# A change to a kernel

A Trainium2 kernel in Tile. Each change is traced through the code before it is run; then its result is given, and at the end why.

## The inputs

From the reference program:

~~~python
D_MODEL = 1024
BATCH = 1
SEQ = 1024
DEPTH = 2
N_BRANCH = 4
BRANCH_W = D_MODEL // 4
FOURIER_GROUPS = 4
FOURIER_GW = BRANCH_W // FOURIER_GROUPS
CONV_WIDTH = 31
CONV_PAD = CONV_WIDTH // 2
LN_EPS = 1e-5
HEAD_DIM = 64
HEADS_PER_GROUP = BRANCH_W // HEAD_DIM
DILATED_CFG = ((128, 1), (512, 4), (2048, 16))
N_ATT_GROUPS = len(DILATED_CFG)
ATT_QKV_W = N_ATT_GROUPS * HEADS_PER_GROUP * HEAD_DIM
ROPE_THETA = 10000.0
NEG_BIG = -1e30
POOL_SIZES = (2, 4, 8, 16)
POOL_GROUPS = len(POOL_SIZES)
POOL_GW = BRANCH_W // POOL_GROUPS
NORM_EPS = 1e-6
IN_A = BRANCH_W
IN_B = 2 * BRANCH_W
IN_C = 3 * ATT_QKV_W
IN_D = BRANCH_W
IN_VALUE = IN_A + IN_B + IN_C + IN_D
D_IN = IN_VALUE + N_BRANCH * BRANCH_W
SPLIT_POINTS = (IN_A, IN_A + IN_B, IN_A + IN_B + IN_C, IN_VALUE)
kernel_name = "hybrid_parallel_gated_mixer_encoder"
_drawn_inputs = setup_inputs
def setup_inputs(seed: int = 0) -> dict:
    key = jax.random.key(seed)
    ks = jax.random.split(key, 16)
    f32 = jnp.float32
    def nrm(k, shape, fan_in):
        return jax.random.normal(k, shape, f32) * (fan_in ** -0.5)
    return {
        "x": jax.random.normal(ks[0], (BATCH, SEQ, D_MODEL), f32),
        "norm_g": 1.0 + 0.05 * jax.random.normal(ks[1], (DEPTH, D_MODEL), f32),
        "w_in": nrm(ks[2], (DEPTH, D_MODEL, D_IN), D_MODEL),
        "w_fourier": nrm(ks[3], (DEPTH, BRANCH_W, BRANCH_W), BRANCH_W),
        "conv_w": nrm(ks[4], (DEPTH, CONV_WIDTH, BRANCH_W), CONV_WIDTH),
        "conv_b": 0.02 * jax.random.normal(ks[5], (DEPTH, BRANCH_W), f32),
        "conv_ln_g": 1.0 + 0.05 * jax.random.normal(ks[6], (DEPTH, BRANCH_W), f32),
        "conv_ln_b": 0.02 * jax.random.normal(ks[7], (DEPTH, BRANCH_W), f32),
        "w_pw": nrm(ks[8], (DEPTH, BRANCH_W, BRANCH_W), BRANCH_W),
        "w_pool": nrm(ks[9], (DEPTH, POOL_GROUPS, POOL_GW, POOL_GW), POOL_GW),
        "pool_scale": 1.0 + 0.1 * jax.random.normal(ks[10], (DEPTH, BRANCH_W), f32),
        "w_branch": nrm(ks[11], (DEPTH, N_BRANCH, BRANCH_W, D_MODEL), BRANCH_W),
        "w_gate": nrm(ks[12], (DEPTH, N_BRANCH, D_MODEL, D_MODEL), D_MODEL),
        "b_gate": 0.1 * jax.random.normal(ks[13], (DEPTH, N_BRANCH, D_MODEL), f32),
        "w_out": nrm(ks[14], (DEPTH, D_MODEL, D_MODEL), D_MODEL),
        "final_g": 1.0 + 0.05 * jax.random.normal(ks[15], (D_MODEL,), f32),
    }
def setup_inputs(seed=0):
    import zlib
    import numpy as np
    out = dict(_drawn_inputs(seed))
    spreads = {}
    factors = {'conv_b': 5.53, 'conv_ln_g': 3.534, 'conv_ln_b': 8.0, 'b_gate': 2.677}
    for name, (base, spread) in spreads.items():
        noise = np.random.default_rng([zlib.crc32(name.encode()), seed]).standard_normal(out[name].shape)
        drawn = base * np.exp(spread * noise) if base else spread * noise
        out[name] = __import__('jax').numpy.asarray(drawn.astype(out[name].dtype))
    for name, factor in factors.items():
        out[name] = (out[name] * factor).astype(out[name].dtype)
    return out
~~~

## The kernel

This version passes the check below. Parts that the changes do not touch are left out, as marked.

~~~python
from contextlib import ExitStack, contextmanager
import numpy as np
import concourse.bass as bass
import concourse.tile as tile
from concourse import mybir
from concourse._compat import with_exitstack
F32 = mybir.dt.float32
F32R = mybir.dt.float32r
AF = mybir.ActivationFunctionType
ALU = mybir.AluOpType
P = 128
S = 1024
H = 512
KC = 8
DEPTH = 2
TAPS = 31
# ... lines 17 to 23 stand in the diff
K_ID, K_M, K_M2, K_BC, K_BS, K_ED, K_IS, K_SG, K_O1, K_O2, K_N = (
    0, 128, 384, 512, 640, 768, 800, 802, 804, 806, 808)
class Net:
    def __init__(self, ctx, tc, a):
        self.tc, self.nc, self.a = tc, tc.nc, a
        pool = lambda name, bufs, **k: ctx.enter_context(tc.tile_pool(name=name, bufs=bufs, **k))
        self.cst = pool("cst", 1)
        self.wp = pool("wp", 3)
        self.sp = pool("sp", 1)
        self.tp = pool("tp", NT)
        self.sm = pool("sm", 4)
        self.ps = pool("ps", 4, space=bass.MemoryType.PSUM)
        self.dr = pool("dr", 1, space=bass.MemoryType.DRAM)
        self.lanes = {}
    def start(self, lane, gen):
        self.lanes.setdefault(lane, []).append(gen)
    def step(self, lane):
        q = self.lanes[lane]
        while q:
            try:
                next(q[0])
                return
            except StopIteration:
                q.pop(0)
# ... lines 48 to 53 stand in the diff
    def slot(self, name, dt=F32, w=S, tag="A"):
        shape, bufs = {"H": (S, NH), "M": (S, NM), "A": (SLOTW, NA)}[tag]
        return self.sp.tile([P, shape], dt, tag=tag, name=name, bufs=bufs)[:, :w]
    @contextmanager
    def later(self, n):
        self.tc.cur_priority += n
        yield
        self.tc.cur_priority -= n
    def half_pair(self, name, tag):
        t = self.slot(name, F32R, tag=tag)
        return t[:, 0:H], t[:, H:S]
    def t2(self, name, dt=F32):
        return self.tp.tile([P, H], dt, tag="t", name=name)
    def mm(self, name):
        return self.ps.tile([P, H], F32, tag="mm", name=name)
    def aux(self, name):
        return self.ps.tile([P, H], F32, tag="aux", name=name)
    def split(self, hi, lo, src):
        self.nc.scalar.activation(out=hi, in_=src, func=AF.Copy)
        self.nc.vector.tensor_tensor(out=lo, in0=src, in1=hi.bitcast(F32), op=ALU.subtract)
    def load_unit(self, src, kc=KC, n=P, tag="w", rb=2, b=3):
        raw = self.wp.tile([P, kc, n], F32, tag=tag + "r", name=tag + "r", bufs=rb)
        hi = self.wp.tile([P, kc, n], F32R, tag=tag + "h", name=tag + "h", bufs=b)
        lo = self.wp.tile([P, kc, n], F32R, tag=tag + "l", name=tag + "l", bufs=b)
        with self.tc.high_priority(offset=AHEAD):
            self.nc.sync.dma_start(out=raw, in_=src)
            self.split(hi, lo, raw)
        return hi, lo
    def passes(self, ps, pairs, main=False):
        n = len(pairs)
        for i, ((wh, wl), (xh, xl)) in enumerate(pairs):
            mm = self.nc.tensor.matmul
# ... lines 86 to 108 stand in the diff
    def tok_stat(self, chunks, ones, name):
        ps = self.aux(name)
        for j in range(4):
            for i, ch in enumerate(chunks):
                self.nc.tensor.matmul(ps[:, 2 * j:2 * j + 2], ch[:, j * P:(j + 1) * P], ones,
                                      start=(i == 0), stop=(i == len(chunks) - 1))
        return ps[:, 0:8].rearrange("p (j t) -> p j t", t=2)[:, :, 0]
    def rstd(self, var, eps, name):
        nc = self.nc
        t = self.sm.tile([P, 4], F32, tag="r1", name="t_" + name)
        nc.vector.tensor_scalar(out=t, in0=var, scalar1=eps, scalar2=None, op0=ALU.add)
        s = self.sm.tile([P, 4], F32, tag="r2", name="s_" + name)
        nc.scalar.activation(out=s, in_=t, func=AF.Sqrt)
        y = self.sm.tile([P, 4], F32, tag="r3", name="y_" + name)
        nc.vector.reciprocal(out=y, in_=s)
        e = self.sm.tile([P, 4], F32, tag="r4", name="e_" + name)
        nc.vector.tensor_tensor(out=e, in0=y, in1=y, op=ALU.mult)
        nc.vector.tensor_tensor(out=e, in0=e, in1=t, op=ALU.mult)
        nc.vector.tensor_scalar(out=e, in0=e, scalar1=-0.5, scalar2=1.5, op0=ALU.mult, op1=ALU.add)
        nc.vector.tensor_tensor(out=y, in0=y, in1=e, op=ALU.mult)
        return y
    def spread(self, st, name):
        ps = self.aux(name)
        for j in range(4):
            self.nc.tensor.transpose(ps[:, j * P:(j + 1) * P], st[:, j:j + 1].to_broadcast([P, P]), self.ident)
        return ps
    def sq_acc(self, acc, x, first):
        nc = self.nc
        if first:
            nc.scalar.activation(out=acc, in_=x, func=AF.Square)
        else:
            q = self.t2("sq")
            nc.scalar.activation(out=q, in_=x, func=AF.Square)
# ... lines 142 to 152 stand in the diff
            nc.vector.scalar_tensor_tensor(out=t, in0=xs[k], scalar=gcol(k), in1=r, op0=ALU.mult, op1=ALU.mult)
            emit(k, t)
    def new_h(self):
        return [[None, None] for _ in range(KC)]
    def h_emit(self, h, hf):
        def emit(k, t):
            h[k][hf] = self.half_pair(f"h{k}_{hf}", "H")
            self.split(*h[k][hf], t)
        return emit
    def first_norm(self):
        nc = self.nc
        self.h = self.new_h()
        for hf in range(2):
            xs = []
            acc = self.t2("acc")
            for k in range(KC):
# ... lines 169 to 178 stand in the diff
    def half_unit(self, w, hf, evac):
        ps = self.mm("z")
        self.gemm(ps, w, self.h, hf)
        evac(hf, ps)
    def in_unit(self, l, u, evac):
        w = self.load_unit(self.a["w_in"][l, u])
        for hf in range(2):
            self.half_unit(w, hf, evac)
    def first_units(self, l, units):
        ws = [self.load_unit(self.a["w_in"][l, u]) for u, _ in units]
        for hf in range(2):
            if hf == 1:
                self.finish("norm")
            for w, (_, evac) in zip(ws, units):
                self.half_unit(w, hf, evac)
    def perm_dst(self, ap, g, hf):
        if g == 0:
            return ap[:, hf * H:hf * H + H]
        r = 4 if g == 1 else 16
        n = H // r
        return ap.rearrange("p (r n) -> p r n", r=r)[:, :, hf * n:(hf + 1) * n]
    def perm_src(self, ap, g):
        if g == 0:
            return ap
        return ap.rearrange("p (n r) -> p r n", r=4 if g == 1 else 16)
    def rope_unit(self, l, u, g, cos, sin, name):
        nc = self.nc
        hi, lo = self.slot(name + "h", F32R), self.slot(name + "l", F32R)
        def evac(hf, ps):
            sl = slice(hf * H, hf * H + H)
            r = self.t2("rot")
            for b in (0, 64):
                nc.scalar.activation(out=r[b:b + 32], in_=ps[b + 32:b + 64], func=AF.Copy)
                nc.scalar.activation(out=r[b + 32:b + 64], in_=ps[b:b + 32], func=AF.Copy)
            t = self.t2("rt")
            nc.vector.tensor_tensor(out=t, in0=ps, in1=cos[:, sl], op=ALU.mult)
            nc.vector.tensor_tensor(out=r, in0=r, in1=sin[:, sl], op=ALU.mult)
            nc.vector.tensor_tensor(out=t, in0=t, in1=r, op=ALU.add)
            self.split(self.perm_dst(hi, g, hf), self.perm_dst(lo, g, hf), self.perm_src(t, g))
        self.in_unit(l, u, evac)
        return hi, lo
    def v_unit(self, l, u, g):
        vt = self.slot("vt", tag="M")
        def evac(hf, ps):
            self.nc.scalar.activation(out=self.perm_dst(vt, g, hf), in_=self.perm_src(ps, g), func=AF.Copy)
        self.in_unit(l, u, evac)
        return vt
    def v_tiles(self, vt, g, where):
        nc = self.nc
        L = (1024, 256, 64)[g]
# ... lines 229 to 231 left out
        else:
            for base in range(0, S, L):
                edge += [base, base + L - 64]
                full += list(range(base + 64, base + L - 64, P))
        for offs, rows, nm in ((full, P, "vf"), (edge, 64, "ve")):
            if not offs:
                continue
            hi, lo = self.slot(nm + "h", F32R, tag="M"), self.slot(nm + "l", F32R, tag="M")
            for b in range(0, len(offs), 4):
                part = offs[b:b + 4]
                ps = self.aux("vtr")
                for i, o in enumerate(part):
                    nc.tensor.transpose(ps[:rows, i * P:(i + 1) * P], vt[:, o:o + rows], self.ident)
                    cs = slice((b + i) * P, (b + i + 1) * P)
                    where[o] = (hi[:rows, cs], lo[:rows, cs], rows)
                cs = slice(b * P, (b + len(part)) * P)
                self.split(hi[:rows, cs], lo[:rows, cs], ps[:rows, :len(part) * P])
                yield
    def att_group(self, l, hp, g, cos, sin, done):
# ... lines 251 to 257 stand in the diff
        yield from self.v_tiles(vt, g, v)
        o = self.slot(f"o{g}")
        st = self.sm.tile([P, 8, 4], F32, tag="st", name=f"st{g}", bufs=4)
        L = (1024, 256, 64)[g]
        def window(t):
            q0 = t * P
            if g == 2:
                return q0, [q0], self.mask2
            base = q0 // L * L
            a, b = max(base, q0 - 64), min(base + L, q0 + 192)
# ... lines 268 to 351 stand in the diff
        sc = self.dr.tile([S, 4], F32, name=f"sc_{l}_{hp}_{g}")
        if g == 1:
            dst = sc.rearrange("(j p r) c -> p r j c", p=P, r=4)
            for r in range(4):
                nc.sync.dma_start(out=dst[:, r], in_=st[:, 2 * r:2 * r + 2])
        else:
            dst = sc.rearrange("(n t two) c -> two n t c", t=8, two=2)
            for two in range(2):
                nc.sync.dma_start(out=dst[two], in_=st[64 * two:64 * two + 64])
        nat = self.sm.tile([P, 8, 4], F32, tag="nat", name=f"nat{g}", bufs=4)
        nc.sync.dma_start(out=nat, in_=sc.rearrange("(t p) c -> p t c", p=P))
# ... lines 363 to 370 stand in the diff
        m = sm("m")
        nc.vector.tensor_tensor(out=m, in0=ms[0], in1=ms[1], op=ALU.max)
        nc.vector.tensor_tensor(out=m, in0=m, in1=ms[2], op=ALU.max)
        es = []
        for g in range(3):
            e = sm(f"e{g}")
            nc.vector.tensor_tensor(out=e, in0=ms[g], in1=m, op=ALU.subtract)
            nc.scalar.activation(out=e, in_=e, func=AF.Exp)
            es.append(e)
        z, t = sm("z"), sm("t")
        nc.vector.tensor_tensor(out=z, in0=ds[0], in1=es[0], op=ALU.mult)
        for g in (1, 2):
            nc.vector.tensor_tensor(out=t, in0=ds[g], in1=es[g], op=ALU.mult)
            nc.vector.tensor_tensor(out=z, in0=z, in1=t, op=ALU.add)
        nc.vector.reciprocal(out=z, in_=z)
        fx = []
        for g in range(3):
            nc.vector.tensor_tensor(out=es[g], in0=es[g], in1=z, op=ALU.mult)
            f = self.slot("fx").rearrange("p (t h c) -> p t h c", t=8, h=2)
# ... lines 390 to 397 stand in the diff
                ps = self.aux("fb")
                for j in range(4):
                    nc.tensor.transpose(ps[:, j * P:(j + 1) * P], fx[g][:, 4 * hf + j], self.ident)
                og = groups[g][0][:, sl]
                nc.vector.tensor_tensor(out=og, in0=og, in1=ps, op=ALU.mult)
                if g:
                    nc.vector.tensor_tensor(out=out[:, sl], in0=out[:, sl], in1=og, op=ALU.add)
                yield
        out_to.append(out)
    def gate_evac(self, gp):
        nc = self.nc
        def evac(hf, ps):
            sl = slice(hf * H, hf * H + H)
            sg = self.t2("sg")
            nc.scalar.activation(out=sg, in_=ps, func=AF.Sigmoid)
            nc.vector.tensor_tensor(out=gp[:, sl], in0=ps, in1=sg, op=ALU.mult)
        return evac
    def gate_path(self, l, n, c):
        gp = self.slot(f"gp{n}{c}")
        self.in_unit(l, U_GP + 2 * n + c, self.gate_evac(gp))
        return gp
    def to_gated(self, ys):
        out = []
        for c in range(2):
            out.append([])
            for hf in range(2):
                g = self.half_pair("g", "A")
                self.split(*g, ys[c][:, hf * H:hf * H + H])
                out[c].append(g)
        return out
# ... lines 428 to 436 left out
    def pool_windows(self, c, up):
        nc = self.nc
        def add(src, d0, d1, lo, hi, r, nm):
# ... lines 440 to 442 left out
        al, up_r = slice(0, P), slice(64, P)
        s2 = add(up, -1, 0, 1, 1039, al, "s2")
        if c == 0:
            fin = [(s2, slice(0, 64)), (add(s2, -1, 1, 2, 1038, up_r, "s4"), up_r)]
        else:
            s4 = add(s2, -1, 1, 2, 1038, al, "s4")
            s8 = add(s4, -2, 2, 4, 1036, al, "s8")
            fin = [(s8, slice(0, 64)), (add(s8, -4, 4, 8, 1032, up_r, "s16"), up_r)]
        for s, r in fin:
            for e, lo in ((0, 8), (8, S)):
                ed = self.c[r, K_ED + 16 * c + e:K_ED + 16 * c + e + 8]
                nc.vector.tensor_tensor(out=s[r, lo:lo + 8], in0=s[r, lo:lo + 8], in1=ed, op=ALU.mult)
            nc.vector.scalar_tensor_tensor(out=up[r, 8:8 + S], in0=s[r, 8:8 + S], scalar=self.c[r, K_IS + c:K_IS + c + 1],
                                           in1=up[r, 8:8 + S], op0=ALU.mult, op1=ALU.subtract)
    def pool_mix(self, l, ups, gps, park):
        nc = self.nc
        for c, up in enumerate(ups):
            w = self.load_unit(self.a["w_pool"][l, c:c + 1].rearrange("k p n -> p k n"), kc=1, tag="b", rb=2, b=3)
            for hf in range(2):
# ... lines 462 to 468 stand in the diff
                nc.vector.scalar_tensor_tensor(out=t, in0=ps, scalar=self.p(l, C_PS + c), in1=gps[c][:, sl],
                                               op0=ALU.mult, op1=ALU.mult)
                nc.sync.dma_start(out=park[c, :, sl], in_=t)
    def pool(self, l):
        park = self.dr.tile([2, P, S], F32, name=f"park{l}")
        ups = [self.slot(f"up{c}", w=SLOTW) for c in range(2)]
        gps = [self.slot(f"gp3{c}") for c in range(2)]
        units = [(U_D + c, self.pool_evac(c, ups[c])) for c in range(2)]
        units += [(U_GP + 6 + c, self.gate_evac(gps[c])) for c in range(2)]
        self.first_units(l, units[:3])
        self.in_unit(l, *units[3])
        self.start("pool", self.pool_mix(l, ups, gps, park))
        return park
    def pool_gated(self, park):
        out = []
        for c in range(2):
            out.append([])
            for hf in range(2):
                t = self.t2("unpark")
                self.nc.sync.dma_start(out=t, in_=park[c, :, hf * H:hf * H + H])
                g = self.half_pair("g", "A")
                self.split(*g, t)
                out[c].append(g)
        return out
    def fourier_in(self, l, c):
        nc = self.nc
        uv = self.sm.tile([P, 2], F32, tag=f"uv{c}", name=f"uv{c}", bufs=2)
        held, out = [], []
        def evac(hf, ps):
# ... lines 498 to 503 left out
            for op in (ALU.add, ALU.subtract):
# ... lines 505 to 508 left out
                self.split(*x, u)
                out.append(x)
                if op == ALU.add:
                    j = self.t2("uj")
                    alt = lambda x: x.rearrange("p (a b) -> p a b", b=2)
                    nc.vector.tensor_tensor_reduce(out=alt(j), in0=alt(u), in1=self.sgn, scale=1.0, scalar=0.0,
                                                   op0=ALU.mult, op1=ALU.add, accum_out=uv[:, 1:2])
            nc.scalar.activation(out=uv[:, 0:1], in_=b[:, 0:1], func=AF.Copy)
            nc.vector.tensor_tensor(out=uv[:, 1:2], in0=uv[:, 1:2], in1=b[:, 0:1], op=ALU.add)
        self.in_unit(l, U_A + c, evac)
        return out + [uv]
    def fourier_pq(self, l, us, res):
        nc = self.nc
        wf = self.t2("wf").rearrange("p (c o) -> p c o", c=2)
        nc.sync.dma_start(out=wf, in_=self.a["w_fourier"][l])
        gc, gch, gcl = self.slot("gc"), self.slot("gch", F32R), self.slot("gcl", F32R)
        for c in range(2):
            ps = self.aux("gcp")
            for i, col in enumerate((K_BC, K_BS)):
# ... lines 528 to 535 stand in the diff
            for i in range(2):
                xs = slice(j * P, j * P + P)
                pairs = []
                for c in range(2):
                    gs = slice(c * H + i * 256, c * H + i * 256 + 256)
                    pairs.append(((us[c][i][0][:, xs], us[c][i][1][:, xs]), (gch[:, gs], gcl[:, gs])))
                self.passes(ps[:, i * 256:i * 256 + 256], pairs)
# ... lines 543 to 549 stand in the diff
            for c in range(2):
                nc.tensor.matmul(ps[:, 0:2], gc[:, c * H + o * P:c * H + o * P + P], us[c][2], start=(c == 0), stop=(c == 1))
            e = self.sm.tile([P, 2], F32, tag="fe", name="fe", bufs=4)
            nc.scalar.activation(out=e, in_=ps[:, 0:2], func=AF.Copy)
            ends.append(e)
        res += [pq, ends]
    def fourier_out(self, l, res, ys):
# ... lines 557 to 559 left out
        alt = lambda x: x.rearrange("p (a b) -> p a b", b=2)
        for i in range(2):
            w = [self.load_unit(self.a["dft"][i, t], kc=2, n=H, tag="w") for t in range(2)]
            for o in range(2):
                ps = self.aux("dft")
# ... lines 565 to 571 stand in the diff
                                                   op0=ALU.mult, op1=ALU.add)
                    acc.append(t)
                else:
                    y = self.slot(f"fy{o}")
                    t = acc[o]
                    nc.vector.tensor_tensor(out=y[:, 0:H], in0=t, in1=ps, op=ALU.subtract)
                    nc.vector.tensor_tensor(out=y[:, S - 1:H:-1], in0=t[:, 1:H], in1=ps[:, 1:H], op=ALU.add)
                    nc.scalar.activation(out=y[:, H:H + 1], in_=ends[o][:, 1:2], func=AF.Copy)
                    ys.append(y)
    def times_gate(self, l, n, ys):
        for c in range(2):
            gp = self.gate_path(l, n, c)
            self.nc.vector.tensor_tensor(out=ys[c], in0=ys[c], in1=gp, op=ALU.mult)
    def conv_in(self, l, c):
        nc = self.nc
        u = self.slot(f"cu{c}")
        def ev_a(hf, ps):
            nc.scalar.activation(out=u[:, hf * H:hf * H + H], in_=ps, func=AF.Copy)
        self.in_unit(l, U_CA + c, ev_a)
        def ev_g(hf, ps):
            sl = slice(hf * H, hf * H + H)
            sg = self.t2("cg")
            nc.scalar.activation(out=sg, in_=ps, func=AF.Sigmoid)
            nc.vector.tensor_tensor(out=u[:, sl], in0=u[:, sl], in1=sg, op=ALU.mult)
        self.in_unit(l, U_CG + c, ev_g)
        return u
    def conv_taps(self, l, us):
        nc = self.nc
        ys = []
        for c, u in enumerate(us):
            y = self.slot(f"cy{c}")
            tap = lambda j: self.p(l, C_CW + c * TAPS + j)
            nc.vector.tensor_scalar(out=y, in0=u, scalar1=tap(15), scalar2=self.p(l, C_CB + c), op0=ALU.mult, op1=ALU.add)
            for j in range(TAPS):
# ... lines 606 to 609 left out
                nc.vector.scalar_tensor_tensor(out=y[:, a:b], in0=u[:, a + o:b + o], scalar=tap(j), in1=y[:, a:b],
                                               op0=ALU.mult, op1=ALU.add)
            ys.append(y)
        return ys
    def conv_mix(self, l, ys, gps):
        nc = self.nc
        ones = self.c[:, K_O2:K_O2 + 2]
        ws = [self.load_unit(self.a["w_pw"][l, c], kc=2, tag="b", rb=2, b=3) for c in range(2)]
        for hf in range(2):
            sl = slice(hf * H, hf * H + H)
# ... lines 620 to 626 stand in the diff
                nc.vector.tensor_tensor(out=ys[c][:, sl], in0=ys[c][:, sl], in1=mb, op=ALU.subtract)
# ... lines 628 to 639 stand in the diff
                yc = ys[c][:, sl]
                nc.vector.tensor_tensor(out=yc, in0=yc, in1=r, op=ALU.mult)
                sg = self.t2("csg")
                nc.scalar.activation(out=sg, in_=yc, func=AF.Sigmoid, scale=self.p(l, C_LG + c), bias=self.p(l, C_LB + c))
                nc.scalar.activation(out=yc, in_=yc, func=AF.Identity, scale=self.p(l, C_LG + c), bias=self.p(l, C_LB + c))
                nc.vector.tensor_tensor(out=yc, in0=yc, in1=sg, op=ALU.mult)
# ... lines 646 to 654 stand in the diff
                nc.vector.tensor_tensor(out=ys[c][:, sl], in0=ps, in1=gps[c][:, sl], op=ALU.mult)
    def merge(self, l, n, gated, first):
        nc = self.nc
        for d in range(KC):
            w = self.load_unit(self.a["w_gate"][l, n, d])
            wb = self.load_unit(self.a["w_branch"][l, n, d], kc=2, tag="b", rb=2, b=3)
            if first and d % 2 == 0:
                pair = [self.slot(f"macc{d}_{hf}", tag="M") for hf in range(2)]
            if first:
                self.macc.append([t[:, (d % 2) * H:(d % 2) * H + H] for t in pair])
            for hf in range(2):
                pg = self.mm("pg")
                self.gemm(pg, w, self.h, hf)
                py = self.mm("py")
                self.gemm(py, wb, gated, hf, main=False)
                sg = self.t2("msg")
                nc.scalar.activation(out=sg, in_=pg, func=AF.Sigmoid, bias=self.p(l, C_BG + 8 * n + d))
                acc = self.macc[d][hf]
                if first:
                    nc.vector.tensor_tensor(out=acc, in0=py, in1=sg, op=ALU.mult)
                else:
                    nc.vector.tensor_tensor(out=sg, in0=py, in1=sg, op=ALU.mult)
                    nc.vector.tensor_tensor(out=acc, in0=acc, in1=sg, op=ALU.add)
    def out_proj(self, l):
# ... lines 679 to 683 left out
        for hf in range(2):
            sl = slice(hf * H, hf * H + H)
# ... lines 686 to 691 left out
            for d in range(KC):
# ... lines 693 to 701 left out
                if not last:
                    nc.sync.dma_start(out=self.x1[d, :, sl], in_=x)
                self.sq_acc(acc, x, d == 0)
                xs.append(x)
            if last:
                def emit(k, t, sl=sl):
                    nc.sync.dma_start(out=self.a["out"][k, :, sl], in_=t)
                self.start("norm", self.norm(acc, xs, lambda k: self.fg[:, k:k + 1], emit, f"f{hf}"))
            else:
                self.start("norm", self.norm(acc, xs, lambda k: self.p(l + 1, C_G + k), self.h_emit(self.h, hf), f"n{l}_{hf}"))
        if last:
            self.finish("norm")
    def layer(self, l):
        nc = self.nc
        park = self.pool(l)
        cos, sin = self.slot("cos", tag="M"), self.slot("sin", tag="M")
        nc.sync.dma_start(out=cos, in_=self.a["rope"][0])
        nc.sync.dma_start(out=sin, in_=self.a["rope"][1])
        att = []
        for hp in range(2):
# ... lines 722 to 747 stand in the diff
def mixer_encoder(ctx: ExitStack, tc: tile.TileContext, a):
    if MANUAL:
# ... lines 750 to 755 stand in the diff
def _constants():
    f = np.float32
    c = np.zeros((P, K_N), f)
    c[:, K_ID:K_ID + P] = np.eye(P, dtype=f)
    p, i = np.arange(P)[:, None], np.arange(256)[None, :]
# ... lines 761 to 764 left out
    for col, fn in ((K_BC, np.cos), (K_BS, np.sin)):
        for b in (0, 64):
            c[b:b + 64, col + b:col + b + 64] = fn(ang) / 256.0
    pos = np.concatenate([np.arange(8), np.arange(S - 8, S)])
    for ch in range(2):
        for half in range(2):
            size = 2 ** (1 + 2 * ch + half)
            lo = np.clip(pos - size // 2, 0, S - 1)
            hi = np.clip(pos + size - 1 - size // 2, 0, S - 1)
            c[64 * half:64 * half + 64, K_ED + 16 * ch:K_ED + 16 * ch + 16] = size / (hi - lo + 1).astype(np.float64)
# ... lines 775 to 781 left out
    cos, sin = np.cos(a).T.astype(f), np.sin(a).T.astype(f)
# ... lines 783 to 788 left out
def _layout(x, norm_g, w_in, w_fourier, conv_w, conv_b, conv_ln_g, conv_ln_b, w_pw,
            w_pool, pool_scale, w_branch, w_gate, b_gate, w_out, final_g):
    D = DEPTH
    cols = lambda v, n: np.asarray(v).reshape(D, n, P).transpose(2, 0, 1)
    par = np.empty((P, D, C_N), np.float32)
# ... lines 794 to 801 left out
    wp = np.zeros((D, 2, P, P), np.float32)
# ... lines 803 to 832 left out
~~~

## The check

Each version is built for the chip and then run in the instruction-level simulator with its race detector on. The run must end, and the outputs must be finite and agree with the reference within bounds. A version can fail by a data race, a semaphore race, a deadlock, NaN or inf, wrong values, a read of memory that it has not written, or a refusal by the build. The simulator fills memory that was never written with NaN and refuses most reads of bytes that still belong to an earlier tile. Tile gives a tile its slot at its first write; tiles of one tag take their slots in the order in which the code first writes them, while other ready work may be reordered; a deadlock over slots is found when the kernel is built.

## Change 1, to the kernel above

~~~diff
--- before.py
+++ after.py
@@ -17,7 +17,8 @@
 NEG = -8e30
 SLOTW = 1040
 AHEAD = 300
-MANUAL = False
+MANUAL = True
+LATER = 1500
 NH, NM, NA, NT = 16, 8, 11, 10
 U_A, U_CA, U_CG, U_Q, U_K, U_V, U_D, U_GP = 0, 2, 4, 6, 12, 18, 24, 26
 C_G, C_CW, C_CB, C_LG, C_LB, C_PS, C_BG, C_N = 0, 8, 70, 72, 74, 76, 78, 110
@@ -48,6 +49,9 @@
     def tick(self):
         for lane in list(self.lanes):
             self.step(lane)
+    def wait(self, n):
+        for _ in range(n):
+            yield
     def finish(self, lane):
         while self.lanes.get(lane):
             self.step(lane)
@@ -86,23 +90,26 @@
             mm(ps, wh, xh, start=(i == 0), stop=False)
             mm(ps, wh, xl, start=False, stop=False)
             mm(ps, wl, xh, start=False, stop=(i == n - 1))
-            if main and i % 4 == 3:
+            if main and i % 2 == 1:
                 self.tick()
     def gemm(self, ps, w, x, hf, main=True):
         self.passes(ps, [((w[0][:, k], w[1][:, k]), xk[hf]) for k, xk in enumerate(x)], main)
     def setup(self):
         nc = self.nc
         self.c = self.cst.tile([P, K_N], F32, name="consts")
-        nc.sync.dma_start(out=self.c, in_=self.a["consts"])
         c = self.c
         self.ident = c[:, K_ID:K_ID + P]
         self.mask = c[:, K_M:K_M + 256]
         self.mask2 = c[:, K_M2:K_M2 + P]
         self.sgn = c[:, K_SG:K_SG + 2].unsqueeze(1).to_broadcast([P, H // 2, 2])
         self.par = self.cst.tile([P, DEPTH, C_N], F32, name="params")
-        nc.sync.dma_start(out=self.par, in_=self.a["params"])
         self.fg = self.cst.tile([P, KC], F32, name="fg")
-        nc.sync.dma_start(out=self.fg, in_=self.a["final_g"])
+    def load_constants(self):
+        dma = self.nc.sync.dma_start
+        dma(out=self.c, in_=self.a["consts"])
+        dma(out=self.par, in_=self.a["params"])
+        dma(out=self.fg, in_=self.a["final_g"])
+    def dram_scratch(self):
         self.x1 = self.dr.tile([KC, P, S], F32, name="x1")
     def p(self, l, col):
         return self.par[:, l, col:col + 1]
@@ -142,11 +149,10 @@
             nc.vector.tensor_tensor(out=acc, in0=acc, in1=q, op=ALU.add)
     def norm(self, acc, xs, gcol, emit, name):
         nc = self.nc
-        yield
+        yield from self.wait(2)
         var = self.tok_stat([acc], self.c[:, K_O1:K_O1 + 2], "v_" + name)
         y = self.rstd(var, 1e-6, name)
-        yield
-        yield
+        yield from self.wait(3)
         r = self.spread(y, "r_" + name)
         for k in range(KC):
             t = self.t2("nt")
@@ -169,10 +175,13 @@
                 if k % 2 == 0:
                     pair = self.slot(f"x0_{hf}_{k}", tag="M").rearrange("p (d t) -> p d t", d=2)
                 x = pair[:, k % 2]
-                with self.tc.high_priority(offset=10 * AHEAD):
+                with self.tc.high_priority(offset=(10 - 8 * hf) * AHEAD):
                     nc.sync.dma_start(out=x, in_=self.a["xT"][k, :, hf * H:hf * H + H])
                 self.sq_acc(acc, x, k == 0)
                 xs.append(x)
+            if hf == 0:
+                with self.tc.high_priority(offset=9 * AHEAD):
+                    self.load_constants()
             self.start("norm", self.norm(acc, xs, lambda k: self.p(0, C_G + k), self.h_emit(self.h, hf), f"n0_{hf}"))
             if hf == 0:
                 self.finish("norm")
@@ -251,7 +260,7 @@
         q = self.rope_unit(l, U_Q + 2 * g + hp, g, cos, sin, "q")
         k = self.rope_unit(l, U_K + 2 * g + hp, g, cos, sin, "k")
         vt = self.v_unit(l, U_V + 2 * g + hp, g)
-        self.start("att", self.att_tiles(l, hp, g, q, k, vt, done))
+        self.start(f"att{g % 2}", self.att_tiles(l, hp, g, q, k, vt, done))
     def att_tiles(self, l, hp, g, q, k, vt, done):
         nc = self.nc
         v = {}
@@ -268,84 +277,76 @@
             m0 = a - (q0 - 64)
             return a, [a, q0 + 64], self.mask[:, m0:m0 + b - a]
         mm = nc.tensor.matmul
-        def scores(t0):
+        def scores(t):
             s = [self.aux("s0"), self.aux("s1")]
-            p = [self.t2("p0"), self.t2("p1")]
-            for i in range(2):
-                a, _, mask = window(t0 + i)
-                n = mask.shape[1]
-                qs = slice((t0 + i) * P, (t0 + i) * P + P)
-                for u, (x, y) in enumerate(((0, 0), (0, 1), (1, 0))):
-                    for h in range(2):
-                        r = slice(64 * h, 64 * h + 64)
-                        mm(s[h][:, i * 256:i * 256 + n], q[x][r, qs], k[y][r, a:a + n], start=(u == 0), stop=(u == 2))
-            for i in range(2):
-                t = t0 + i
-                _, _, mask = window(t)
-                hs = slice(i * 256, i * 256 + mask.shape[1])
-                nm = self.sm.tile([P, 2], F32, tag="nm", name="nm", bufs=4)
-                for h in range(2):
-                    nc.vector.tensor_tensor_reduce(out=p[h][:, hs], in0=s[h][:, hs], in1=mask, scale=0.125, scalar=-3.0e38,
-                                                   op0=ALU.add, op1=ALU.max, accum_out=st[:, t, h:h + 1])
-                nc.vector.tensor_scalar(out=nm, in0=st[:, t, 0:2], scalar1=-1.0, scalar2=None, op0=ALU.mult)
-                for h in range(2):
-                    nc.scalar.activation(out=p[h][:, hs], in_=p[h][:, hs], func=AF.Exp, bias=nm[:, h:h + 1],
-                                         accum_out=st[:, t, 2 + h:3 + h])
-            return p
-        def transposed(t0, p):
-            pts = []
-            for i in range(2):
-                a, chunks, _ = window(t0 + i)
-                pt = self.aux("pt")
-                ph, pl = self.t2("ph", F32R), self.t2("pl", F32R)
-                rows = [v[c][2] for c in chunks]
-                for ci, c in enumerate(chunks):
-                    for h in range(2):
-                        cs = slice(ci * 256 + h * P, ci * 256 + h * P + P)
-                        off = i * 256 + c - a
-                        nc.tensor.transpose(pt[:rows[ci], cs], p[h][:, off:off + rows[ci]], self.ident)
-                if len(set(rows)) == 1:
-                    rs, w = rows[0], 256 * len(rows)
-                    self.split(ph[:rs, :w], pl[:rs, :w], pt[:rs, :w])
-                else:
-                    for ci, rs in enumerate(rows):
-                        cs = slice(ci * 256, ci * 256 + 256)
-                        self.split(ph[:rs, cs], pl[:rs, cs], pt[:rs, cs])
-                pts.append((ph, pl))
-            return pts
-        def weighted(t0, pts):
-            for i, (ph, pl) in enumerate(pts):
-                t = t0 + i
-                q0 = t * P
-                _, chunks, _ = window(t)
-                pv = self.aux("pv")
-                pairs = []
-                for ci, c in enumerate(chunks):
-                    cs = slice(ci * 256, ci * 256 + 256)
-                    vh, vl, rs = v[c]
-                    pairs.append(((vh, vl), (ph[:rs, cs], pl[:rs, cs])))
-                self.passes(pv[:, 0:256], pairs)
+            p = self.t2("p")
+            a, _, mask = window(t)
+            n = mask.shape[1]
+            qs = slice(t * P, t * P + P)
+            for u, (x, y) in enumerate(((0, 0), (0, 1), (1, 0))):
                 for h in range(2):
                     r = slice(64 * h, 64 * h + 64)
-                    src = pv[r, h * P:(h + 1) * P]
-                    if g == 0:
-                        dst = o[r, q0:q0 + P]
-                    elif g == 1:
-                        pos = q0 % L
-                        dst = o[r].rearrange("p (n d) -> p d n", d=4)[:, q0 // L, pos:pos + P]
-                    else:
-                        src = src.rearrange("p (d n) -> p d n", d=2)
-                        dst = o[r].rearrange("p (n d) -> p d n", d=16)[:, 2 * t:2 * t + 2]
-                    nc.scalar.activation(out=dst, in_=src, func=AF.Copy)
-        pend = None
-        for t0 in range(0, 8, 2):
-            if pend:
-                weighted(*pend)
-            p = scores(t0)
+                    mm(s[h][:, :n], q[x][r, qs], k[y][r, a:a + n], start=(u == 0), stop=(u == 2))
+            nm = self.sm.tile([P, 2], F32, tag="nm", name="nm", bufs=4)
+            for h in range(2):
+                nc.vector.tensor_tensor_reduce(out=p[:, h * 256:h * 256 + n], in0=s[h][:, :n], in1=mask, scale=0.125,
+                                               scalar=-3.0e38, op0=ALU.add, op1=ALU.max, accum_out=st[:, t, h:h + 1])
+            nc.vector.tensor_scalar(out=nm, in0=st[:, t, 0:2], scalar1=-1.0, scalar2=None, op0=ALU.mult)
+            for h in range(2):
+                ph = p[:, h * 256:h * 256 + n]
+                nc.scalar.activation(out=ph, in_=ph, func=AF.Exp, bias=nm[:, h:h + 1], accum_out=st[:, t, 2 + h:3 + h])
+            return p
+        def transposed(t, p):
+            a, chunks, _ = window(t)
+            pt = self.aux("pt")
+            ph, pl = self.t2("ph", F32R), self.t2("pl", F32R)
+            rows = [v[c][2] for c in chunks]
+            for ci, c in enumerate(chunks):
+                for h in range(2):
+                    cs = slice(ci * 256 + h * P, ci * 256 + h * P + P)
+                    off = h * 256 + c - a
+                    nc.tensor.transpose(pt[:rows[ci], cs], p[:, off:off + rows[ci]], self.ident)
+            if len(set(rows)) == 1:
+                rs, w = rows[0], 256 * len(rows)
+                self.split(ph[:rs, :w], pl[:rs, :w], pt[:rs, :w])
+            else:
+                for ci, rs in enumerate(rows):
+                    cs = slice(ci * 256, ci * 256 + 256)
+                    self.split(ph[:rs, cs], pl[:rs, cs], pt[:rs, cs])
+            return ph, pl
+        def weighted(t, ph, pl):
+            q0 = t * P
+            _, chunks, _ = window(t)
+            pv = self.aux("pv")
+            pairs = []
+            for ci, c in enumerate(chunks):
+                cs = slice(ci * 256, ci * 256 + 256)
+                vh, vl, rs = v[c]
+                pairs.append(((vh, vl), (ph[:rs, cs], pl[:rs, cs])))
+            self.passes(pv[:, 0:256], pairs)
+            for h in range(2):
+                r = slice(64 * h, 64 * h + 64)
+                src = pv[r, h * P:(h + 1) * P]
+                if g == 0:
+                    dst = o[r, q0:q0 + P]
+                elif g == 1:
+                    pos = q0 % L
+                    dst = o[r].rearrange("p (n d) -> p d n", d=4)[:, q0 // L, pos:pos + P]
+                else:
+                    src = src.rearrange("p (d n) -> p d n", d=2)
+                    dst = o[r].rearrange("p (n d) -> p d n", d=16)[:, 2 * t:2 * t + 2]
+                nc.scalar.activation(out=dst, in_=src, func=AF.Copy)
+        ps, pts = {}, {}
+        for t in range(10):
+            if t < 8:
+                ps[t] = scores(t)
             yield
-            pend = t0, transposed(t0, p)
+            if 1 <= t < 9:
+                pts[t - 1] = transposed(t - 1, ps.pop(t - 1))
             yield
-        weighted(*pend)
+            if t >= 2:
+                weighted(t - 2, *pts.pop(t - 2))
+            yield
         if g == 0:
             done.append((o, st))
             return
@@ -363,8 +364,9 @@
         done.append((o, nat))
     def att_mix(self, groups, out_to):
         nc = self.nc
-        yield
-        yield
+        while len(groups) < 3:
+            yield
+        yield from self.wait(4)
         sm = lambda nm: self.sm.tile([P, 8, 2], F32, tag="x" + nm, name="x" + nm, bufs=2)
         ms = [st[:, :, 0:2] for _, st in groups]
         ds = [st[:, :, 2:4] for _, st in groups]
@@ -390,8 +392,7 @@
             nc.vector.tensor_copy(out=f, in_=es[g].unsqueeze(3).to_broadcast([P, 8, 2, 64]))
             fx.append(f.rearrange("p t h c -> p t (h c)"))
         out = groups[0][0]
-        yield
-        yield
+        yield from self.wait(4)
         for hf in range(2):
             sl = slice(hf * H, hf * H + H)
             for g in range(3):
@@ -462,7 +463,7 @@
                 sl = slice(hf * H, hf * H + H)
                 x = self.t2("poh", F32R), self.t2("pol", F32R)
                 self.split(*x, up[:, 8 + hf * H:8 + hf * H + H])
-                yield
+                yield from self.wait(2)
                 ps = self.aux("ppy")
                 self.passes(ps, [((w[0][:, 0], w[1][:, 0]), x)])
                 t = self.t2("pg")
@@ -528,8 +529,7 @@
                 nc.tensor.matmul(ps[:, i * 256:i * 256 + 256], self.c[:, col:col + P], wf[:, c], start=True, stop=True)
             nc.scalar.activation(out=gc[:, c * H:c * H + H], in_=ps, func=AF.Copy)
         self.split(gch, gcl, gc)
-        yield
-        yield
+        yield from self.wait(4)
         pq = []
         for j in range(4):
             ps = self.aux("pq")
@@ -543,7 +543,7 @@
             x = self.half_pair("pqs", "M")
             self.split(*x, ps)
             pq.append(x)
-            yield
+            yield from self.wait(2)
         ends = []
         for o in range(2):
             ps = self.aux("fe")
@@ -565,7 +565,7 @@
                 cs = slice(i * 256 + o * P, i * 256 + o * P + P)
                 self.passes(ps, [((pq[j][0][:, cs], pq[j][1][:, cs]), (w[j // 2][0][:, j % 2], w[j // 2][1][:, j % 2]))
                                  for j in range(4)])
-                yield
+                yield from self.wait(3)
                 if i == 0:
                     t = self.t2(f"ft{o}")
                     nc.vector.scalar_tensor_tensor(out=alt(t), in0=self.sgn, scalar=ends[o][:, 0:1], in1=alt(ps),
@@ -620,7 +620,7 @@
             mu = self.tok_stat([y[:, sl] for y in ys], ones, "cmu")
             ms = self.sm.tile([P, 4], F32, tag="cm", name="cm")
             nc.vector.tensor_copy(out=ms, in_=mu)
-            yield
+            yield from self.wait(2)
             mb = self.spread(ms, "cmb")
             sq = []
             for c in range(2):
@@ -628,12 +628,10 @@
                 q = self.t2(f"csq{c}")
                 nc.scalar.activation(out=q, in_=ys[c][:, sl], func=AF.Square)
                 sq.append(q)
-            yield
-            yield
+            yield from self.wait(3)
             var = self.tok_stat(sq, ones, "cva")
             rs = self.rstd(var, 1e-5, "c")
-            yield
-            yield
+            yield from self.wait(4)
             r = self.spread(rs, "crb")
             x = []
             for c in range(2):
@@ -646,9 +644,7 @@
                 xc = self.t2("csh", F32R), self.t2("csl", F32R)
                 self.split(*xc, yc)
                 x.append({hf: xc})
-            yield
-            yield
-            yield
+            yield from self.wait(6)
             for c in range(2):
                 ps = self.aux("cp")
                 self.gemm(ps, ws[c], x, hf, main=False)
@@ -722,26 +718,27 @@
             done = []
             for g in range(3):
                 self.att_group(l, hp, g, cos, sin, done)
-            self.start("att", self.att_mix(done, att))
+            self.start("mix", self.att_mix(done, att))
         uf = [self.fourier_in(l, c) for c in range(2)]
         cu = [self.conv_in(l, 0)]
         res, fy = [], []
         self.start("fou", self.fourier_pq(l, uf, res))
         self.start("fou", self.fourier_out(l, res, fy))
         cu.append(self.conv_in(l, 1))
-        with self.later(600):
+        with self.later(LATER):
             cy = self.conv_taps(l, cu)
         cgp = [self.gate_path(l, 1, c) for c in range(2)]
         self.finish("fou")
         self.times_gate(l, 0, fy)
-        self.finish("att")
+        for lane in ("att0", "att1", "mix"):
+            self.finish(lane)
         self.times_gate(l, 2, att)
         self.macc = []
         self.merge(l, 0, self.to_gated(fy), True)
+        self.merge(l, 3, self.pool_gated(park), False)
         self.start("conv", self.conv_mix(l, cy, cgp))
-        self.merge(l, 3, self.pool_gated(park), False)
+        self.merge(l, 2, self.to_gated(att), False)
         self.finish("conv")
-        self.merge(l, 2, self.to_gated(att), False)
         self.merge(l, 1, self.to_gated(cy), False)
         self.out_proj(l)
 @with_exitstack
@@ -750,6 +747,7 @@
         ctx.enter_context(tc.manual_schedule(engines={mybir.EngineType.PE}))
     net = Net(ctx, tc, a)
     net.setup()
+    net.dram_scratch()
     net.first_norm()
     for l in range(DEPTH):
         net.layer(l)
~~~

### Trace

**Step 1. The hunks, in order.**
1. `MANUAL = True`, `LATER = 1500`: the PE enters `tc.manual_schedule`.
2. `wait(n)`: yields n times.
3. `passes` ticks at `i % 2 == 1`; constant DMAs move to `load_constants`; `x1` moves to `dram_scratch`.
4. `norm`: 2 and 3 yields.
5. `first_norm`: priorities 3000 and 600; constants load at 2700 after the first half.
6. `att_group` starts lane `att0` or `att1`.
7. `att_tiles`: per tile, one `p` of tag "t", `s0`/`s1`/`pt`/`pv` of tag "aux", three yields per trip, ten trips.
8. `att_mix` waits for three groups, then 4 and 4 yields.
9. Pool, Fourier and conv yields grow.
10. `layer`: lane `mix`, three finishes, merge order 0, 3, 2, 1 with conv beside merge 2.
11. `net.dram_scratch()` added.

**Step 2. Are constants read before they are written?** `setup` only forms views. `sq_acc` uses `x`, `acc`, `q`. The first reader, `self.c[:, K_O1:K_O1 + 2]`, is inside the `norm` generator, which runs only after `load_constants` was traced. The line `self.load_constants()` stands before `self.start("norm", ...)`, so the dependencies are recorded. `x1` exists before `layer`. Nothing is wrong here.

**Step 3. Are the new attention shapes right?** `s[h][:, :n]` with n at most 256 lies in one bank. `p[:, h * 256:h * 256 + n]` fits the 512 columns. In `transposed`, `off = h * 256 + c - a`: for g = 0, t = 3, a = 320 and the chunks 320 and 448 give offsets 0 and 128 (h = 0), 256 and 384 (h = 1). For t = 0, a = 0, n = 192, chunks 0 (64 rows) and 64 (128 rows): offsets 0 and 64, ending at 192. All of these columns are written by the reduce. Each score group in a bank finishes alone, since h = 0 and h = 1 use separate banks. The trips: t = 0 does scores(0); t = 1 scores(1), transposed(0); t = 2 scores(2), transposed(1), weighted(0); t = 9 weighted(7). Every tile passes through once.

**Step 4. Does the append order of `done` matter?** Each entry pairs its own `o` with its own statistics, and the sum in `att_mix` is symmetric in the groups. A different order would only rename terms.

**Step 5. Number the ticks.** A main `gemm` has 8 pairs, ticking at i = 1, 3, 5, 7: four ticks. A unit has two halves, eight ticks; an `att_group` has three units, 24 ticks. Let tick 0 be the start of hp 0, g 0. Then hp 0 g 1 units fill ticks 1–24, g 2 units 25–48, hp 1 g 0 units 49–72, hp 1 g 1 units 73–96 (q 73–80, k 81–88, v 89–96).

Lane `att0` runs hp 0 g 0 from tick 1: v_tiles has 7 full and 2 edge tiles, so 2 + 1 yields; scores(t) is step 4 + 3t and weighted(t) is step 12 + 3t. scores(7) is tick 25, weighted(7) tick 33, done at 34. Lane `att1` runs g 1 from tick 25: 4 full and 8 edge tiles, 3 yields; scores(7) tick 49, done at 58. `att0` then runs g 2 from tick 49. Its window uses only `[q0]`, eight tiles of 128; lines 229 to 231 are left out, but those eight keys need two batches. scores(7) is then tick 72, weighted(7) tick 80, and step 33 at tick 81 appends `done`. A yield more or less would shift what follows together, because `step` pops the finished generator and enters hp 1 g 0 in that same call.

**Step 6. Tag "M" (8 slots) in hp 0: do two groups' v tiles fit?** At tick 25: `cos`, `sin`, four of g 0, `vt` of g 1: seven. `vf` hi takes the eighth; lo waits for `vt`, whose last transposes are tick 27. The `ve` pair waits for g 0's weighted(7), tick 33. The first g 1 matmul needing `ve` is weighted(0), its step 12, tick 36. Two "vtr" banks stay held meanwhile; the other two of four serve `s0`/`s1`, `pt`, `pv` in turn. hp 0 gets through.

**Step 7. Tag "A" (11 slots) at the mix of hp 0.** `mix` steps after `att0` and `att1`. At tick 81 `while len(groups) < 3` ends; `self.wait(4)` yields at 81 to 84; tick 85 runs the statistics and writes three tiles by `self.slot("fx")`, default tag "A". The next `self.wait(4)` yields at 85 to 88, and tick 89 issues `nc.tensor.transpose(..., fx[g][:, 4 * hf + j], self.ident)`.

Live "A" tiles at tick 85:
- `o0`, `o1`, `o2` of hp 0: 3, read by this very mix later.
- hp 1 g 0 `qh`, `ql`, `kh`, `kl`: 4. That group entered its lane at tick 81, so scores(7) is step 25, tick 105.
- hp 1 g 1 `qh`, `ql`: 2, written after tick 76, unread before tick 97.
- hp 1 g 1 `kh`, `kl`: 2, first written by the evacuation after tick 84.

That is 3 + 4 + 2 + 2 = 11 = `NA`. No slot is free for any `fx`. Even if g 1's k pair came after, 9 + 3 = 12 would exceed 11 and the third `fx` would lack a slot.

**Step 8. Can anything release one in time?** The `o` tiles go only after the mix multiplies, which need the transposes. hp 1 g 0's q and k go after the score matmuls of tick 105. The PE is manually scheduled, taken as the order in which the code issues, so it reaches tick 89 first. There the transpose of `fx` waits for `nc.vector.tensor_copy(out=f, ...)`, which waits for a slot, which waits for PE matmuls behind that transpose. The cycle is closed. Before the change one lane "att" ran the mix before hp 1 g 0's scores began, with different spacing; the separate `mix` lane and PE order are new.

**Step 9. The "M" tag again, in hp 1.** hp 1 g 0's weighted(7) would be step 33, tick 113. hp 1 g 1 enters at tick 97, its weighted(0) is tick 108, needing `ve` key 0. Held: `cos`, `sin` (g 2's k rope reads them after tick 108), four of g 0, two `vf`: 8 of 8. `ve` cannot be placed before tick 113. This is a second cycle of the same kind, later.

**Step 10. Remaining places.** The "t" tag holds up to 5 per attention lane after `transposed`, 10 for two lanes; `weighted` frees two without a new "t" tile, so this alone does not prove a cycle. `finish` of `att0`, `att1`, then `mix` terminates in Python. The pool generator has 8 yields and ends long before `pool_gated`. Merge sums commute, and `finish("conv")` precedes `to_gated(cy)`.

**Step 11. Weighing.** The cycle of step 7 does not depend on timing: slots of a tag follow code order and the PE follows its issue order, so it is met on every schedule. Step 9 would follow it. No fault of values, race or legality was found ahead of them. The forecast is a deadlock over slots, found when the kernel is built.

Verdict before the run: it deadlocks (chance of passing: 7 in 100).

### Result

The version deadlocked.

~~~text
DeadlockException: Deadlock detected!
Tile bh_5051 (needed by I-5054, InstActivation from kernel.py::76) is waiting for a slot of tag 'bh' (without tag= or offset=, a tile's tag is its name) of pool 'wp' (bufs=3); all of that tag's slots are held by bh_4801, bh_4885, bh_4967.
Tile br_5216 (needed by I-5219, InstDMACopy from kernel.py::83) is waiting for a slot of tag 'br' (without tag= or offset=, a tile's tag is its name) of pool 'wp' (bufs=2); all of that tag's slots are held by br_5050, br_5132.
Tile fx_2529 (needed by I-2530, InstTensorCopy from kernel.py::392) is waiting for a slot of tag 'A' of pool 'sp' (bufs=11); all of that tag's slots are held by kh_1991, kh_2413, kl_1992, kl_2414, o0_883, o1_1368, o2_1870, qh_1801, qh_2301, ql_1802, ql_2302.
Tile wh_3224 (needed by I-3227, InstActivation from kernel.py::76) is waiting for a slot of tag 'wh' (without tag= or offset=, a tile's tag is its name) of pool 'wp' (bufs=3); all of that tag's slots are held by wh_2594, wh_2775, wh_3007.
Tile wr_3566 (needed by I-3569, InstDMACopy from kernel.py::83) is waiting for a slot of tag 'wr' (without tag= or offset=, a tile's tag is its name) of pool 'wp' (bufs=2); all of that tag's slots are held by wr_3223, wr_3381.
If the tiles on a line above must be live at the same time, raise bufs= for their tag or give some of them another tag.
  line 826, in kernel: with tile.TileContext(nc) as tc:
~~~

## Trying a fix

Steps 7 and 8 found this fault: fx_2529, needed by I-2530 at line 392, meets the eleven listed holders of tag 'A' (bufs=11). The patch transposes es directly, needing no slot. Step 9's tag "M" cycle is mended too: four or fewer key tiles share one slot.

~~~diff
--- before.py
+++ after.py
@@ -246,5 +246,8 @@
             if not offs:
                 continue
-            hi, lo = self.slot(nm + "h", F32R, tag="M"), self.slot(nm + "l", F32R, tag="M")
+            if len(offs) > 4:
+                hi, lo = self.slot(nm + "h", F32R, tag="M"), self.slot(nm + "l", F32R, tag="M")
+            else:
+                hi, lo = self.half_pair(nm, "M")
             for b in range(0, len(offs), 4):
                 part = offs[b:b + 4]
@@ -386,10 +389,6 @@
             nc.vector.tensor_tensor(out=z, in0=z, in1=t, op=ALU.add)
         nc.vector.reciprocal(out=z, in_=z)
-        fx = []
         for g in range(3):
             nc.vector.tensor_tensor(out=es[g], in0=es[g], in1=z, op=ALU.mult)
-            f = self.slot("fx").rearrange("p (t h c) -> p t h c", t=8, h=2)
-            nc.vector.tensor_copy(out=f, in_=es[g].unsqueeze(3).to_broadcast([P, 8, 2, 64]))
-            fx.append(f.rearrange("p t h c -> p t (h c)"))
         out = groups[0][0]
         yield from self.wait(4)
@@ -397,9 +396,12 @@
             sl = slice(hf * H, hf * H + H)
             for g in range(3):
-                ps = self.aux("fb")
-                for j in range(4):
-                    nc.tensor.transpose(ps[:, j * P:(j + 1) * P], fx[g][:, 4 * hf + j], self.ident)
                 og = groups[g][0][:, sl]
-                nc.vector.tensor_tensor(out=og, in0=og, in1=ps, op=ALU.mult)
+                for h in range(2):
+                    r = slice(64 * h, 64 * h + 64)
+                    ps = self.aux("fb")
+                    for j in range(4):
+                        factor = es[g][:, 4 * hf + j, h:h + 1].to_broadcast([P, P])
+                        nc.tensor.transpose(ps[:, j * P:(j + 1) * P], factor, self.ident)
+                    nc.vector.tensor_tensor(out=og[r], in0=og[r], in1=ps[r], op=ALU.mult)
                 if g:
                     nc.vector.tensor_tensor(out=out[:, sl], in0=out[:, sl], in1=og, op=ALU.add)
~~~

The mix now takes no "A" slot, and its broadcast transposes follow the form in spread. In hp 1, "M" holds cos, sin, three tiles of g 0 and three of g 1: exactly 8 once vt goes. Each mix half uses six "aux" banks in turn instead of three, each emptied by VectorE. Later "A", "M" or "t" demand in the Fourier and out_proj lines, partly left out, could hide another cycle, so a pass is likely but not certain. Chance of passing: 66 in 100.

The patched version passed the check.

The run confirms that the patched version builds and agrees with the reference; it was not run on a chip. The patch cures the fault and keeps both lanes and the manual order. It gives up one transpose per block for two. "needing no slot" holds for tag "A" only: `self.aux("fb")` now takes twelve tiles per mix. The tag "M" hunk was not run alone. Its counts for g 0 and g 1 follow from the printed `else:` branch, but the condition that sends a group there stands in left-out lines.

## Why change 1 failed

The rule that decides the case: a slot is given at first write and held until the last access. The transposes of `fx` make the first write of `self.aux("fb")`, and the scores that would free q and k write later tiles of tag "aux", so code order alone already puts the transposes first. Before the change `fx` also used tag "A". By the old yields and ticks, with two transpose batches taken for group 2, the mix reached `fx` when only the three `o` tiles and the q and k tiles of hp 1 g 0 had been written. That is seven tiles, so three more fitted in eleven slots.

On a chip. The build stops while the instructions are being ordered, so no program exists and nothing reaches a chip.

The trace in hindsight. Step 7 decided it: its 3 + 4 + 2 + 2 = 11 matches the message's holders, and its note that the k pair is written after tick 84 agrees with that pair standing among them.

Step 5 guessed two transpose batches for group 2 over left-out lines, and step 8 took the manual PE order to be code order; the result fits both. Step 8 did not need that guess, since the code order of tag "aux" already puts the transposes of `fx` ahead of the later scores.

The second cycle, of step 9, recounts, but the message lists no "M" tile and the patched version mended it together with the first, so no run shows whether it would have stopped the build. Step 10's doubt on tag "t" ends for the patched version, which built with both lanes.

To carry over. When generators move to separate lanes or their spacing changes, list the tiles of each tag alive at every first write that moved. Where they fill the tag, check that enough of them are released by work that does not wait for the new tile, be it by the data it reads, through an engine's fixed order or through the order of first writes in a tag.
